# A change to a kernel

A Trainium2 kernel in Tile. Each change is traced through the code before it is run; then its result is given, and at the end why.

## The inputs

From the reference program:

~~~python
D_MODEL = 1024
BATCH = 1
SEQ = 512
DEPTH = 2
N_MIXERS = 4
EPS = 1e-6
Q_BLOCK = 128
D_FF = 4 * D_MODEL
DSA_HEADS = 8
DSA_HEAD_DIM = D_MODEL // DSA_HEADS
IDX_HEADS = 8
IDX_DIM = 64
TOPK_MAX = 256
DSA_IN = 3 * D_MODEL + IDX_HEADS * IDX_DIM + IDX_DIM + IDX_HEADS
CONV_WIDTH = 31
MLA_HEADS = 16
MLA_Q_LORA = 384
MLA_KV_LORA = 256
MLA_NOPE = 64
MLA_ROPE = 32
MLA_V = 64
ROPE_THETA = 10000.0
MLA_IN = MLA_Q_LORA + MLA_KV_LORA + MLA_ROPE
GDN_HEADS = 8
GDN_DK = 128
GDN_DV = 128
GDN_CONV = 4
GDN_CHUNK = 64
GDN_HK = GDN_HEADS * GDN_DK
GDN_HV = GDN_HEADS * GDN_DV
GDN_IN = 2 * GDN_HK + 2 * GDN_HV + 2 * GDN_HEADS
kernel_name = 'hybrid_dsa_conformer_mla_gdn_trunk'
_first_inputs = setup_inputs
_narrow_inputs = setup_inputs
~~~

The reference program's inputs, by name, type and shape:

~~~text
x: float32 [1, 512, 1024]
norm_mix_g: float32 [2, 1024]
norm_mlp_g: float32 [2, 1024]
final_g: float32 [1024]
mlp_w1: float32 [2, 1024, 4096]
mlp_w2: float32 [2, 4096, 1024]
dsa_w_in: float32 [1, 1024, 3656]
dsa_idx_k_g: float32 [1, 64]
dsa_idx_k_b: float32 [1, 64]
dsa_w_out: float32 [1, 1024, 1024]
conv_w_pw1: float32 [1, 1024, 2048]
conv_b_pw1: float32 [1, 2048]
conv_w_dw: float32 [1, 31, 1024]
conv_b_dw: float32 [1, 1024]
conv_ln_g: float32 [1, 1024]
conv_ln_b: float32 [1, 1024]
conv_w_pw2: float32 [1, 1024, 1024]
conv_b_pw2: float32 [1, 1024]
mla_w_in: float32 [0, 1024, 672]
mla_q_norm_g: float32 [0, 384]
mla_w_uq: float32 [0, 384, 1536]
mla_kv_norm_g: float32 [0, 256]
mla_w_ukv: float32 [0, 256, 2048]
mla_w_out: float32 [0, 1024, 1024]
gdn_w_in: float32 [0, 1024, 4112]
gdn_conv_w: float32 [0, 4, 3072]
gdn_a_log: float32 [0, 8]
gdn_dt_bias: float32 [0, 8]
gdn_o_norm_g: float32 [0, 128]
gdn_w_out: float32 [0, 1024, 1024]
~~~

## The kernel

This version passes the check below. Parts that the changes do not touch are left out, as marked.

~~~python
import math
from contextlib import ExitStack
import concourse.bass as bass
import concourse.tile as tile
from concourse import mybir
from concourse.masks import make_identity
from concourse._compat import with_exitstack
F32 = mybir.dt.float32
F32R = mybir.dt.float32r
# ... lines 10 to 15 stand in the diff
KC = D // P
NB = S // P
DFF = 4096
H = 8
IH = 8
ID = 64
TOPK = 128
TAPS = 31
PAD = TAPS - 1
EPS = 1e-6
# ... lines 26 to 38 stand in the diff
    tc: tile.TileContext,
    x, norm_mix_g, norm_mlp_g, final_g, mlp_w1, mlp_w2,
    dsa_w_in, dsa_idx_k_g, dsa_idx_k_b, dsa_w_out,
    conv_w_pw1, conv_b_pw1, conv_w_dw, conv_b_dw, conv_ln_g, conv_ln_b, conv_w_pw2, conv_b_pw2,
    out,
):
    nc = tc.nc
    const = ctx.enter_context(tc.tile_pool(name="const", bufs=1))
    resid = ctx.enter_context(tc.tile_pool(name="resid", bufs=1))
    wraw = ctx.enter_context(tc.tile_pool(name="wraw", bufs=2))
    tmp = ctx.enter_context(tc.tile_pool(name="tmp", bufs=3))
    acc = ctx.enter_context(tc.tile_pool(name="acc", bufs=4, space=PSUM))
    def rows(w):
        return w.rearrange("(k p) c -> p k c", p=P)
    def load(w, k0, kn, c0, cn):
        t = wraw.tile([P, kn, cn], F32, tag="wraw", name="wraw")
        nc.sync.dma_start(t, rows(w)[:, k0:k0 + kn, c0:c0 + cn])
        return t
    wsplit = []
    def split(src, eng=None, pool=None, tag="w", bufs=None):
        a, b = src.shape[1], src.shape[2]
        hi = (pool or wsplit[-1]).tile([P, a, b], F32R, tag=tag + "hi", name=tag + "hi", bufs=bufs)
        lo = (pool or wsplit[-1]).tile([P, a, b], F32R, tag=tag + "lo", name=tag + "lo", bufs=bufs)
        nc.scalar.activation(hi, src, AF.Copy)
        (eng or nc.vector).tensor_sub(lo, src, hi.bitcast(F32))
        return hi, lo
    def mm3(ps, wh, wl, xh, xl, start, stop):
        nc.tensor.matmul(ps, wh, xh, start=start, stop=False)
        nc.tensor.matmul(ps, wh, xl, start=False, stop=False)
# ... lines 68 to 94 stand in the diff
    ones = const.tile([P, P], F32, name="ones")
# ... lines 96 to 101 stand in the diff
                            pattern=[[-1, P]], channel_multiplier=1)
    mhalf = const.tile([P, 8], F32, name="mhalf")
    nc.gpsimd.memset(mhalf, -0.5)
    pm0 = const.tile([P, 2 * KC], F32, name="pm0")
    pv = const.tile([P, P], F32, name="pv")
    cw = const.tile([P, KC, TAPS], F32, name="cw")
    hT = [resid.tile([P, S], F32, name=f"hT{c}") for c in range(KC)]
    ghi = [resid.tile([P, S], F32R, name=f"ghi{c}") for c in range(KC)]
    glo = [resid.tile([P, S], F32R, name=f"glo{c}") for c in range(KC)]
    g2 = list(zip(ghi, glo))
    vecs = {}
    def vec(name, c=0):
        if name == "mix":
            return pm0[:, c:c + 1]
        return pv[:, vecs[name] + c:vecs[name] + c + 1]
    def scaled(c, g, src=None, cs=slice(0, S)):
        src = hT[c][:, cs] if src is None else src
        nc.scalar.activation(ghi[c][:, cs], src, AF.Copy, scale=g)
        nc.vector.scalar_tensor_tensor(glo[c][:, cs], src, g, ghi[c][:, cs].bitcast(F32),
                                       op0=OP.mult, op1=OP.subtract)
    def inv_root(ps, n, scale, name):
        v = tmp.tile([P, 8], F32, tag="small", name="v")
        nc.vector.tensor_scalar(v[:, :n], ps, scale, EPS, op0=OP.mult, op1=OP.add)
        r = tmp.tile([P, 8], F32, tag=name, name=name, bufs=1)
        nc.gpsimd.tensor_tensor(r[:, :n], v[:, :n], mhalf[:, :n], op=OP.pow)
        return r[:, :n]
    def broadcast(cols, n, ps):
        dg = tmp.tile([P, NB, P], F32, tag="sq", name="diag")
        for b in range(n):
            nc.vector.tensor_scalar(dg[:, b, :], ident, cols[:, b:b + 1], None, op0=OP.mult)
            nc.tensor.matmul(ps[:, b * P:(b + 1) * P], ones, dg[:, b, :], start=True, stop=True)
        t = tmp.tile([P, S], F32, tag="rmsb", name="rmsb", bufs=1)
        nc.scalar.activation(t[:, :n * P], ps[:, :n * P], AF.Copy)
        return t
    def rms_start():
        return [tmp.tile([P, S], F32, tag="ss", name="ss", bufs=1), {}]
    def rms_add(st, c, cs=slice(0, S)):
        sq = tmp.tile([P, S], F32, tag="sq", name="sq")
        nc.scalar.activation(sq[:, cs], hT[c][:, cs], AF.Square)
        ss, seen = st
        if cs.start not in seen:
            seen[cs.start] = sq
        elif seen[cs.start] is not None:
            nc.gpsimd.tensor_add(ss[:, cs], seen[cs.start][:, cs], sq[:, cs])
# ... lines 146 to 153 stand in the diff
    w_in = dsa_w_in[0]
    with tc.tile_pool(name="wsplit_att", bufs=5) as ws, \
            tc.tile_pool(name="att", bufs=1) as att, \
            tc.tile_pool(name="att_ps", bufs=2, space=PSUM) as att_ps:
        wsplit.append(ws)
        def lg():
            return att_ps.tile([P, S], F32, tag="lg", name="lg")
        def misc():
            return att_ps.tile([P, S], F32, tag="misc", name="misc")
        nkw = ID + IH
        ki_h = att.tile([P, S], F32R, name="ki_h")
        ki_l = att.tile([P, S], F32R, name="ki_l")
        wi = att.tile([P, NB, IH], F32, name="wi")
        score = [None] + [att.tile([P, (i + 1) * P], F32, name=f"score{i}") for i in range(1, NB)]
        def ev():
            return att.tile([P, S], F32, tag="ev", name="ev", bufs=3)
        with tc.tile_pool(name="setup", bufs=1) as setup:
            warm = setup.tile([P, 8], F32, name="warm")
            nc.scalar.activation(warm, mhalf, AF.Copy)
            vm = setup.tile([2 * KC, P], F32, name="vm")
# ... lines 174 to 177 left out
            for i in range(4):
                xs.append(setup.tile([P, NB, 2 * P], F32, name=f"xs{i}"))
                nc.sync.dma_start(xs[i], xv[:, :, i * 2 * P:(i + 1) * 2 * P])
                xw.append(setup.tile([P, 2, nx], F32, name=f"xw{i}"))
                nc.scalar.dma_start(xw[i], rows(w_in)[:, 2 * i:2 * i + 2, 3 * D:])
# ... lines 183 to 190 left out
            for name, a in (("mlp", norm_mlp_g), ("bpw1", conv_b_pw1), ("bdw", conv_b_dw), ("lng", conv_ln_g),
                            ("lnb", conv_ln_b), ("bpw2", conv_b_pw2)):
# ... lines 193 to 196 left out
            cwr = setup.tile([TAPS, D], F32, name="cwr")
            nc.sync.dma_start(cwr, conv_w_dw[0])
            pm_ps = misc()
            nc.tensor.transpose(pm_ps[:, :2 * KC], vm, ident[:2 * KC, :2 * KC])
            nc.vector.tensor_copy(pm0, pm_ps[:, :2 * KC])
            k_ps, q_ps = bank(), [bank(), bank()]
            def stream(k):
                hi, lo = split(xw[k // 2][:, k % 2:k % 2 + 1, 2 * P:], nc.gpsimd, setup, "xw", 2)
                hi, lo = hi[:, 0, :], lo[:, 0, :]
                first, last = k == 0, k == KC - 1
                mm3(k_ps[:nkw], hi[:, 2 * P:], lo[:, 2 * P:], ghi[k], glo[k], first, last)
                for j in range(2):
                    js = slice(j * P, (j + 1) * P)
                    mm3(q_ps[j][:, P:], hi[:, js], lo[:, js], ghi[k][:, P:], glo[k][:, P:], first, last)
            for c in range(KC):
                ps = misc()
                for b in range(NB):
                    nc.tensor.transpose(ps[:, b * P:(b + 1) * P],
                                        xs[c // 2][:, b, (c % 2) * P:(c % 2 + 1) * P], ident)
                scaled(c, vec("mix", c), ps)
                if c % 2:
                    nc.scalar.activation(hT[c], ps, AF.Copy)
                else:
                    nc.vector.tensor_copy(hT[c], ps)
# ... lines 221 to 229 left out
            for i in range(4):
                for b in range(NB):
                    sq = tmp.tile([P, S], F32, tag="sq", name="sq")
# ... lines 233 to 252 left out
            for b in range(NB):
                nc.vector.tensor_scalar(kc[:, b, :], kt[:, b, :ID], mu[:, b:b + 1], None, op0=OP.subtract)
            ksq = setup.tile([P, NB, ID], F32, tag="ksq", name="ksq")
            nc.vector.tensor_mul(ksq, kc, kc)
            var = setup.tile([P, NB], F32, tag="var", name="var")
            nc.vector.reduce_sum(var, ksq, axis=mybir.AxisListType.X)
            kr = inv_root(var, NB, 1.0 / ID, "kr")
            kn = ev().rearrange("p (b r d) -> p b r d", b=NB, r=2)
            kn_ps = misc()
            for b in range(NB):
                for r in range(2):
                    nc.vector.tensor_scalar(kn[:, b, r, :], kc[:, b, :], kr[:, b:b + 1], None, op0=OP.mult)
                nc.tensor.transpose(kn_ps[:, b * P:(b + 1) * P], kn[:, b].rearrange("p a d -> p (a d)"), ident)
            kif = ev()
            nc.vector.tensor_scalar(kif, kn_ps, vec("ikg"), vec("ikb"), op0=OP.mult, op1=OP.add)
            nc.scalar.activation(ki_h, kif, AF.Copy)
            nc.vector.tensor_sub(ki_l, kif, ki_h.bitcast(F32))
            def q_rest(j):
                q_ps.append(bank())
                for k2 in range(0, KC, 2):
                    hi, lo = split(xw[k2 // 2][:, :, (j - 2) * P:(j - 1) * P], None, setup, "xv", 2)
                    for z in range(2):
                        k = k2 + z
                        mm3(q_ps[j][:, P:], hi[:, z, :], lo[:, z, :], ghi[k][:, P:], glo[k][:, P:],
                            k == 0, k == KC - 1)
            q_rest(2)
            q_rest(3)
            cps = misc()
            for c in range(KC):
                nc.tensor.transpose(cps[:, c * 32:c * 32 + TAPS], cwr[:, c * P:(c + 1) * P], ident[:TAPS, :TAPS])
            nc.vector.tensor_copy(cw, cps[:, :KC * 32].rearrange("p (c t) -> p c t", t=32)[:, :, :TAPS])
        def evac2(ps, th, tl, cs=slice(0, S), eng=nc.vector):
            f = ev()[:, cs]
            nc.vector.tensor_mul(f, ps[:, cs], rrow[:, cs])
            nc.scalar.activation(th, f, AF.Copy)
            eng.tensor_sub(tl, f, th.bitcast(F32))
        with tc.tile_pool(name="heads", bufs=1) as heads:
            vps, vh, vl, v3, v_raw = [], [], [], [], []
            def v_part(half, ks):
                for k in ks:
                    if k == 0:
                        vps[:] = [bank(f"vps{b}") for b in range(NB)]
                    if k % 4 == 0:
                        v_raw[:] = [load(w_in, k, 4, 2 * D + half * S, S)]
                    hi, lo = split(v_raw[0][:, k % 4:k % 4 + 1, :], nc.gpsimd)
                    for b in range(NB):
                        tb = slice(b * P, (b + 1) * P)
                        mm3(vps[b], ghi[k][:, tb], glo[k][:, tb], hi[:, 0, :], lo[:, 0, :], k == 0, k == KC - 1)
            def v_end():
                vh.clear()
                vl.clear()
                v3.clear()
                for b in range(NB):
                    if b == NB - 1:
                        f = heads.tile([P, S], F32, tag="v3", name="v3")
                        nc.scalar.activation(f, vps[b], AF.Copy, scale=rcol[:, b:b + 1])
                        v3.append(f)
                        continue
                    f = ev()
                    nc.scalar.activation(f, vps[b], AF.Copy, scale=rcol[:, b:b + 1])
                    th = heads.tile([P, S], F32R, tag=f"vh{b}", name="vh")
                    tl = heads.tile([P, S], F32R, tag=f"vl{b}", name="vl")
                    nc.scalar.activation(th, f, AF.Copy)
                    nc.vector.tensor_sub(tl, f, th.bitcast(F32))
                    vh.append(th)
                    vl.append(tl)
            qk = {}
            pr = {"k": proj(w_in[:, D:2 * D], g2, eng=nc.gpsimd), "q": proj(w_in[:, :D], g2, eng=nc.gpsimd)}
            def slot(kind, h, part):
# ... lines 322 to 328 stand in the diff
                for j in range(IH // 2):
                    qh = idx.tile([P, S - P], F32R, tag="qh", name="qh", bufs=4)
                    ql = idx.tile([P, S - P], F32R, tag="ql", name="ql", bufs=4)
                    evac2(q_ps[j], qh, ql, slice(P, S))
                    qi.append((qh, ql))
                def scores(j):
                    qh, ql = qi[j]
                    for i in range(1, NB):
                        n = (i + 1) * P
                        for r in range(2):
                            h = (2 * j + r + IH // 2) % IH
                            rp = slice(r * ID, (r + 1) * ID)
                            q = slice((i - 1) * P, i * P)
                            sp = lg()
                            mm3(sp[:, :n], qh[rp, q], ql[rp, q], ki_h[rp, :n], ki_l[rp, :n], True, True)
                            w = wi[:, i, h:h + 1]
                            if j + r == 0:
                                nc.vector.tensor_scalar(score[i], sp[:, :n], 0.0, w, op0=OP.max, op1=OP.mult)
                            else:
                                rl = idx.tile([P, S], F32, tag="rl", name="rl", bufs=2)
                                nc.scalar.activation(rl[:, :n], sp[:, :n], AF.Relu)
                                nc.vector.scalar_tensor_tensor(score[i], rl[:, :n], w, score[i],
                                                               op0=OP.mult, op1=OP.add)
                def topk(rounds):
                    for _ in rounds:
                        m8s = []
                        for i in range(1, NB):
                            m8s.append(att.tile([P, 8], F32, tag=f"m8{i}", name="m8", bufs=2))
# ... lines 357 to 366 left out
                v_part(0, range(3, KC))
# ... lines 368 to 370 left out
                ahead = [(kind, 2 * z + r) for z in range(2) for kind in "kq" for r in range(2)]
                for r in range(0, TOPK // 8, 2):
                    qk_block(*ahead[r // 2])
                    topk(range(r, r + 2))
                for i in range(1, NB):
                    nc.vector.tensor_scalar(score[i], score[i], CUT, NEG, op0=OP.is_gt, op1=OP.mult)
                bias = [tri] + score[1:]
            with tc.tile_pool(name="att_p", bufs=2) as att_p:
                probs, oT = {}, {}
                def soft(h):
                    kh, kl = qk["k", h]
# ... lines 382 to 385 left out
                    for i in range(NB):
                        n = (i + 1) * P
                        q = slice(i * P, n)
                        lp = lg()
                        nw = max(n, 2 * P)
                        mm3(lp[:, :nw], qh[:, q], ql[:, q], kh[:, :nw], kl[:, :nw], True, True)
                        pt = att_p.tile([P, n], F32, tag=f"p{i}", name="p")
                        nc.vector.tensor_tensor_reduce(pt, lp[:, :n], bias[i], op0=OP.add, op1=OP.min,
                                                       scale=-(P ** -0.5), scalar=3.0e38, accum_out=nm[:, i:i + 1])
                        nc.scalar.activation(pt, pt, AF.Exp, bias=nm[:, i:i + 1], scale=-1.0,
                                             accum_out=sm[:, i:i + 1])
                        pm.append(pt)
# ... lines 398 to 402 left out
                def apply(h):
# ... lines 404 to 406 left out
                    for j in range(NB):
# ... lines 408 to 411 left out
                        if j < NB - 1:
                            th = att_p.tile([P, n], F32R, tag=f"pth{j}", name="pth", bufs=1)
                            tl = att_p.tile([P, n], F32R, tag=f"ptl{j}", name="ptl", bufs=1)
                            nc.scalar.activation(th, tp[:, :n], AF.Copy)
                            nc.vector.tensor_sub(tl, tp[:, :n], th.bitcast(F32))
                            mm3(op[:, j * P:], vh[j][:, hc], vl[j][:, hc], th, tl, j == 0, False)
                        else:
                            tf = att_p.tile([P, n], F32, tag="ptf", name="ptf", bufs=1)
                            nc.scalar.activation(tf, tp[:, :n], AF.Copy)
                            nc.tensor.matmul(op[:, j * P:], v3[0][:, hc], tf, start=False, stop=True)
                    if h < 4:
                        th = heads.tile([P, S], F32R, name=f"oh{h}")
                        tl = heads.tile([P, S], F32R, name=f"ol{h}")
                    else:
                        th, tl = slot("q", h, "h"), slot("q", h, "l")
                    nc.scalar.activation(th, op, AF.Copy)
                    nc.vector.tensor_sub(tl, op, th.bitcast(F32))
                    oT[h] = th, tl
                wo_raw, wo_ps, wo_units = {}, {}, {}
                def wo(j, ks):
                    for k in ks:
                        kh = k // 4
                        if kh not in wo_raw:
                            wo_raw[kh] = load(dsa_w_out[0], kh * 4, 4, 0, S)
                        if j not in wo_ps:
                            wo_ps[j] = bank()
                        if (j, kh) not in wo_units:
                            wo_units[j, kh] = split(wo_raw[kh][:, :, j * P:(j + 1) * P], nc.gpsimd)
                        hi, lo = wo_units[j, kh]
                        mm3(wo_ps[j], hi[:, k % 4, :], lo[:, k % 4, :], *oT[k], k == 0, k == KC - 1)
# ... lines 442 to 459 left out
                v_part(1, range(4, KC))
# ... lines 461 to 468 left out
                soft(7)
                wo(3, range(4))
                apply(6)
                apply(7)
                for j in range(4):
                    wo(j, (4, 5, 6))
                st = rms_start()
                def wo_end(c, ps):
                    nc.vector.tensor_add(hT[c], ps, hT[c])
                    scaled(c, vec("mlp", c))
                    rms_add(st, c)
                for j in range(4):
                    wo(j, (7,))
# ... lines 482 to 669 stand in the diff
        nc.scalar.dma_start(fg, final_g.rearrange("(o d) -> o d", o=1).to_broadcast([P, D]))
        y = [m2.tile([P, D], F32, name=f"y{b}") for b in range(NB)]
        ysq = m2.tile([P, NB, 2], F32, name="ysq")
        def residual():
            for b in range(NB):
                for half in range(2):
                    ps = m2_ps.tile([P, S], F32, tag="misc", name="rt")
                    for z in range(4):
                        c = 4 * half + z
                        nc.tensor.transpose(ps[:, z * P:(z + 1) * P], hT[c][:, b * P:(b + 1) * P], ident)
                    nc.scalar.activation(y[b][:, half * S:(half + 1) * S], ps, AF.Copy)
        def squares(b, half):
            sq = tmp.tile([P, S], F32, tag="sq", name="sq")
            nc.scalar.activation(sq, y[b][:, half * S:(half + 1) * S], AF.Square, accum_out=ysq[:, b, half:half + 1])
        def finish(b):
            s1 = m2.tile([P, 1], F32, tag="fs", name="fs", bufs=2)
            nc.vector.tensor_add(s1, ysq[:, b, 0:1], ysq[:, b, 1:2])
            r1 = inv_root(s1, 1, 1.0 / D, f"fr{b}")
            for half in range(2):
                hs = slice(half * S, (half + 1) * S)
                o = m2.tile([P, S], F32, tag="hr", name="fo", bufs=2)
                nc.vector.scalar_tensor_tensor(o, y[b][:, hs], r1, fg[:, hs], op0=OP.mult, op1=OP.mult)
# ... lines 692 to 698 stand in the diff
            for half in range(2):
                hs = slice(half * S, (half + 1) * S)
                last = g == NG - 1 and half == 1
                dps = [bank(f"dps{b}") for b in range(NB)]
                def mms(b, k, u):
                    tb = slice(b * P, (b + 1) * P)
                    mm3(dps[b], hid[k][0][:, tb], hid[k][1][:, tb], u[0][:, 0, :], u[1][:, 0, :],
                        k == 0, k == KC - 1)
                for k0 in (0, 4):
                    raw = load(w2, k0, 4, half * S, S)
                    units = []
                    for z in range(4):
                        u = split(raw[:, z:z + 1, :])
                        units.append(u)
                        if not (last and k0):
                            for b in range(NB):
                                mms(b, k0 + z, u)
                for b in range(NB):
                    if last:
# ... lines 718 to 720 left out
                    if g == NG - 1:
                        squares(b, half)
                    if last:
                        finish(b)
_INS = ['x', 'norm_mix_g', 'norm_mlp_g', 'final_g', 'mlp_w1', 'mlp_w2',
        'dsa_w_in', 'dsa_idx_k_g', 'dsa_idx_k_b', 'dsa_w_out',
        'conv_w_pw1', 'conv_b_pw1', 'conv_w_dw', 'conv_b_dw', 'conv_ln_g', 'conv_ln_b', 'conv_w_pw2', 'conv_b_pw2']
def kernel(**inputs):
# ... lines 729 to 733 left out
    for name in _INS:
        a = _np.ascontiguousarray(inputs[name])
        arrays[f"in_{name}_dram"] = a
        args.append(nc.dram_tensor(f"in_{name}_dram", a.shape, mybir.dt.from_np(a.dtype), kind="ExternalInput").ap())
    args.append(nc.dram_tensor("out_0_dram", (1, S, D), F32, kind="ExternalOutput").ap())
# ... lines 739 to 742 left out
~~~

## The check

Each version is built for the chip and then run in the instruction-level simulator with its race detector on. The run must end, and the outputs must be finite and agree with the reference within bounds. A version can fail by a data race, a semaphore race, a deadlock, NaN or inf, wrong values, a read of memory that it has not written, or a refusal by the build. The simulator fills memory that was never written with NaN and refuses most reads of bytes that still belong to an earlier tile. Tile gives a tile its slot at its first write; tiles of one tag take their slots in the order in which the code first writes them, while other ready work may be reordered; a deadlock over slots is found when the kernel is built.

## Change 1, to the kernel above

~~~diff
--- before.py
+++ after.py
@@ -10,6 +10,7 @@
 AF = mybir.ActivationFunctionType
 OP = mybir.AluOpType
 PSUM = bass.MemoryType.PSUM
+PE = mybir.EngineType.PE
 P = 128
 S = 512
 D = 1024
@@ -26,13 +27,20 @@
 NEG = -3.0e38
 TAKEN = -3.3e38
 CUT = -3.2e38
-PE_TAPS = (7, 7, 7, 7, 7, 7, 7, 7)
-POOL_TAPS = (11, 11, 11, 11, 11, 11, 11, 9)
-DIAGS = 14
-UNITS = 13
+TAPS0 = ((0, 14), (0, 14), (2, 13), (2, 13), (9, 12), (9, 12), (9, 12), (13, 9))
+TAPS1 = ((12, 8), (12, 8), (12, 8), (12, 8), (12, 8), (12, 8), (12, 8), (12, 8))
+DIAGS = 3
+UNITS = 14
 PROD = 3
-LATE = 2
-MEAN_LAG = 3
+FULL = 4
+EARLY = 4
+PER = 2
+HID = 10
+PILOT = 2
+KEEP = 4
+CHAINS = 2
+DG = 4
+AHEAD = 1
 @with_exitstack
 def kernel_body(
     ctx: ExitStack,
@@ -68,27 +76,31 @@
         nc.tensor.matmul(ps, wl, xh, start=False, stop=stop)
     def bank(name="mm"):
         return acc.tile([P, S], F32, tag="mm", name=name)
-    def proj(w, x2, order=(0, 1), eng=None):
+    def proj(w, x2, eng=None, off=0):
         raws = {}
-        def block(js, cs=slice(0, S), kept=None):
+        def unit(j, kh):
+            i = (j + off) // 2
+            j0, j1 = max(2 * i - off, 0), min(2 * i - off + 2, KC)
+            if i not in raws:
+                if len(raws) > 1:
+                    raws.pop(next(iter(raws)))
+                raws[i] = load(w, 0, KC, j0 * P, (j1 - j0) * P)
+            return split(raws[i][:, kh * 4:kh * 4 + 4, (j - j0) * P:(j - j0 + 1) * P], eng)
+        def block(js, cs=slice(0, S), kept=None, pss=None, ks=range(KC), first=True, last=True):
             kept = {} if kept is None else kept
-            pss = [bank() for _ in js]
-            for kh in order:
+            pss = pss or [bank() for _ in js]
+            for n, k in enumerate(ks):
+                kh = k // 4
                 for j in js:
-                    half, r = divmod(j, 2)
                     if (j, kh) not in kept:
-                        if half not in raws:
-                            if len(raws) > 1:
-                                raws.pop(next(iter(raws)))
-                            raws[half] = load(w, 0, KC, half * 2 * P, 2 * P)
-                        kept[j, kh] = split(raws[half][:, kh * 4:kh * 4 + 4, r * P:(r + 1) * P], eng)
-                for z in range(4):
-                    xh, xl = x2[kh * 4 + z]
-                    for j, ps in zip(js, pss):
-                        hi, lo = kept[j, kh]
-                        mm3(ps[:, cs], hi[:, z, :], lo[:, z, :], xh[:, cs], xl[:, cs],
-                            kh == order[0] and z == 0, kh == order[1] and z == 3)
-            return pss if len(pss) > 1 else pss[0]
+                        kept[j, kh] = unit(j, kh)
+                xh, xl = x2[k]
+                for j, ps in zip(js, pss):
+                    hi, lo = kept[j, kh]
+                    mm3(ps[:, cs], hi[:, k % 4, :], lo[:, k % 4, :], xh[:, cs], xl[:, cs],
+                        first and n == 0, last and n == len(ks) - 1)
+            return pss
+        block.unit = unit
         return block
     ident = const.tile([P, P], F32, name="ident")
     make_identity(nc, ident)
@@ -96,6 +108,8 @@
     nc.gpsimd.memset(ones, 1.0)
     ones_d = const.tile([P, P], F32, name="ones_d")
     nc.gpsimd.memset(ones_d, 1.0 / D)
+    ones_p = const.tile([P, P], F32, name="ones_p")
+    nc.gpsimd.memset(ones_p, 1.0 / (PILOT * P))
     tri = const.tile([P, P], F32, name="tri")
     nc.gpsimd.memset(tri, 0.0)
     nc.gpsimd.affine_select(out=tri, in_=tri, compare_op=OP.is_ge, fill=NEG, base=0,
@@ -146,8 +160,8 @@
             seen[cs.start] = None
         else:
             nc.gpsimd.tensor_add(ss[:, cs], ss[:, cs], sq[:, cs])
-    def rms_cols(st):
-        ps = bank("rms_ps")
+    def rms_cols(st, ps=None):
+        ps = ps or bank("rms_ps")
         for b in range(NB):
             nc.tensor.matmul(ps[:, b:b + 1], st[0][:, b * P:(b + 1) * P], ones[:, 0:1], start=True, stop=True)
         return inv_root(ps[:, :NB], NB, 1.0 / D, "rms")
@@ -322,7 +336,7 @@
                 return heads.tile([P, S], F32R, tag=f"{kind}{h % 4}{part}", name=f"{kind}{part}")
             def qk_block(kind, h):
                 th, tl = slot(kind, h, "h"), slot(kind, h, "l")
-                evac2(pr[kind]([h]), th, tl, eng=nc.gpsimd)
+                evac2(pr[kind]([h])[0], th, tl, eng=nc.gpsimd)
                 qk[kind, h] = th, tl
             with tc.tile_pool(name="idx", bufs=2) as idx:
                 qi = []
@@ -482,188 +496,214 @@
                     wo_end(j, wo_ps[j])
                 oproj = proj(dsa_w_out[0], [oT[h] for h in range(H)])
                 for c in range(4, KC):
-                    wo_end(c, oproj([c]))
-    def up_proj(w, rr, pool, st=None, order=(0, 1)):
-        block = proj(w, g2, order)
+                    wo_end(c, oproj([c])[0])
+    def up_proj(w, rr, pool, st=None, block=None, ahead=()):
+        block = block or proj(w, g2)
         hid = []
         def hidden(ps):
             r = pool.tile([P, S], F32, tag="hr", name="hr", bufs=2)
             nc.vector.scalar_tensor_tensor(r, ps, 0.0, rr[0], op0=OP.max, op1=OP.mult)
             f = pool.tile([P, S], F32, tag="hf", name="hf", bufs=2)
             nc.scalar.activation(f, r, AF.Square)
-            th = pool.tile([P, S], F32R, tag="hh", name="hh", bufs=12)
-            tl = pool.tile([P, S], F32R, tag="hl", name="hl", bufs=12)
+            th = pool.tile([P, S], F32R, tag="hh", name="hh", bufs=HID)
+            tl = pool.tile([P, S], F32R, tag="hl", name="hl", bufs=HID)
             nc.scalar.activation(th, r, AF.Square)
             nc.vector.tensor_sub(tl, f, th.bitcast(F32))
             hid.append((th, tl))
-        ahead = 0
+        done = 0
         if st is not None:
-            first = [block([0])]
+            first = list(ahead) or block([0])
             cols = rms_cols(st)
-            first.append(block([1]))
+            first += block([1]) if len(first) < 2 else []
             rr[:] = [broadcast(cols, NB, bank("bc"))]
             for ps in first:
                 hidden(ps)
-            ahead = 2
-        for j in range(ahead, KC):
-            hidden(block([j]))
+            done = 2
+        for j in range(done, KC):
+            hidden(block([j])[0])
         return hid
     NG = DFF // D
-    ws_ctx = ExitStack()
-    wsplit.append(ws_ctx.enter_context(tc.tile_pool(name="wsplit_mid", bufs=UNITS)))
+    aproj = proj(conv_w_pw1[0][:, :D], g2, off=1)
+    gproj = proj(conv_w_pw1[0][:, D:], g2, off=1)
+    pw1, pw1_kept = [], ({}, {})
+    def pw1_first(k):
+        for i, p in enumerate((aproj, gproj)):
+            if k == 0:
+                pw1_kept[i].update(((0, kh), p.unit(0, kh)) for kh in range(2))
+            ps = p([0], kept=pw1_kept[i], pss=pw1[i:i + 1], ks=(k,), first=k == 0, last=k == KC - 1)
+            if k == 0:
+                pw1.extend(ps)
+    wsplit.append(ctx.enter_context(tc.tile_pool(name="wsplit_mid", bufs=UNITS)))
     with tc.tile_pool(name="mlp", bufs=1) as mlp:
         rr = []
-        for g in range(NG):
+        for g in range(NG - 1):
             hid = up_proj(mlp_w1[0][:, g * D:(g + 1) * D], rr, mlp, st if g == 0 else None)
             down = proj(mlp_w2[0][g * D:(g + 1) * D, :], hid)
-            if g == NG - 1:
-                st = rms_start()
             for c in range(KC):
-                ps = down([c])
-                nc.vector.tensor_add(hT[c], ps, hT[c])
-                if g == NG - 1:
-                    scaled(c, vec("mix", KC + c))
-                    rms_add(st, c)
+                nc.vector.tensor_add(hT[c], down([c])[0], hT[c])
+        hid = up_proj(mlp_w1[0][:, DFF - D:], rr, mlp)
+        down = proj(mlp_w2[0][DFF - D:, :], hid)
+        st = rms_start()
+        with tc.manual_schedule(engines={PE}):
+            for c in range(KC):
+                nc.vector.tensor_add(hT[c], down([c])[0], hT[c])
+                scaled(c, vec("mix", KC + c))
+                rms_add(st, c)
+                if c:
+                    pw1_first(c - 1)
+            aps = aproj([1], kept=pw1_kept[0], ks=range(4), last=False)
+            pw1_first(KC - 1)
+            ps = bank("rms_ps")
+            cols = rms_cols(st, ps)
+            aproj([1], kept=pw1_kept[0], pss=aps, ks=range(4, KC), first=False)
+            rr = [broadcast(cols, NB, ps)]
     HS = S // 2
     halves = [slice(0, HS), slice(HS, S)]
     with tc.tile_pool(name="cv", bufs=1) as cv, \
             tc.tile_pool(name="cv_ps", bufs=2, space=PSUM) as cv_ps:
-        vs = [cv.tile([P, S], F32, name=f"v{c}") for c in range(KC)]
-        mean_e = cv.tile([P, S], F32, name="mean_e")
-        rr = []
+        us = [cv.tile([P, PAD + S], F32, name=f"u{c}") for c in range(KC)]
+        for u in us:
+            nc.gpsimd.memset(u[:, :PAD], 0.0)
+        vs = [u[:, :S] for u in us]
         with tc.tile_pool(name="cv_t", bufs=2) as cv_t:
-            cwh = cv.tile([P, KC, TAPS], F32R, name="cwh")
-            cwl = cv.tile([P, KC, TAPS], F32, name="cwl")
-            nc.vector.tensor_copy(cwh, cw)
-            nc.vector.tensor_sub(cwl, cw, cwh.bitcast(F32))
-            cwhf = cwh.bitcast(F32)
-            aproj = proj(conv_w_pw1[0][:, :D], g2)
-            gproj = proj(conv_w_pw1[0][:, D:], g2)
-            def gated(c, aps, gps, cs=slice(0, S), g=None):
-                us = slice(0 if cs.start == 0 else PAD + cs.start, PAD + cs.stop)
-                if g is None:
-                    u = cv_t.tile([P, PAD + S], F32, tag="u", name="u", bufs=3)
-                    uh = cv_t.tile([P, PAD + S], F32R, tag="uh", name="uh")
-                    ul = cv_t.tile([P, PAD + S], F32R, tag="ul", name="ul")
-                    nc.gpsimd.memset(u[:, :PAD], 0.0)
-                    dg = []
-                    for t in range(PE_TAPS[c]):
-                        dh = cv_t.tile([P, P], F32R, tag="dh", name="dh", bufs=DIAGS)
-                        dl = cv_t.tile([P, P], F32R, tag="dl", name="dl", bufs=DIAGS)
-                        nc.scalar.activation(dh, ident, AF.Copy, scale=cwhf[:, c, t:t + 1])
-                        nc.scalar.activation(dl, ident, AF.Copy, scale=cwl[:, c, t:t + 1])
-                        dg.append((dh, dl))
-                    cps = cv_ps.tile([P, S], F32, tag="conv", name="conv", bufs=3)
-                    pa = cv_t.tile([P, S], F32, tag="pa", name="pa")
-                    g = u, uh, ul, dg, cps, pa
-                u, uh, ul, *_ = g
+            def cbank():
+                return cv_ps.tile([P, S], F32, tag="conv", name="pw2")
+            def gated(c, aps, gps):
                 tg = cv_t.tile([P, S], F32, tag="tg", name="tg")
-                nc.vector.tensor_mul(tg[:, cs], gps[:, cs], rr[0][:, cs])
-                nc.scalar.activation(tg[:, cs], tg[:, cs], AF.Sigmoid, bias=vec("bpw1", KC + c))
-                ta = cv_t.tile([P, S], F32, tag="ta", name="ta")
-                nc.vector.tensor_mul(ta[:, cs], aps[:, cs], rr[0][:, cs])
-                nc.vector.scalar_tensor_tensor(u[:, PAD + cs.start:PAD + cs.stop], ta[:, cs], vec("bpw1", c), tg[:, cs],
-                                               op0=OP.add, op1=OP.mult)
-                nc.scalar.activation(uh[:, us], u[:, us], AF.Copy)
-                nc.vector.tensor_sub(ul[:, us], u[:, us], uh[:, us].bitcast(F32))
-                return g
-            def taps(c, g, cs):
-                u, uh, ul, dg, cps, pa = g
-                def sh(a, t):
-                    return a[:, cs.start + t:cs.stop + t]
-                for t, (dh, dl) in enumerate(dg):
-                    mm3(cps[:, cs], dh, dl, sh(uh, t), sh(ul, t), t == 0, t == len(dg) - 1)
-                p0, d0 = PE_TAPS[c], PE_TAPS[c] + POOL_TAPS[c]
-                nc.scalar.activation(pa[:, cs], sh(u, p0), AF.Identity, bias=vec("bdw", c), scale=cw[:, c, p0:p0 + 1])
-                for t in range(p0 + 1, d0):
-                    pt = cv_t.tile([P, S], F32, tag="pt", name="pt", bufs=PROD)
-                    nc.scalar.activation(pt[:, cs], sh(u, t), AF.Copy, scale=cw[:, c, t:t + 1])
-                    nc.gpsimd.tensor_add(pa[:, cs], pa[:, cs], pt[:, cs])
-                for t in range(d0, TAPS):
-                    nc.vector.scalar_tensor_tensor(cps[:, cs], sh(u, t), cw[:, c, t:t + 1], cps[:, cs],
-                                                   op0=OP.mult, op1=OP.add)
-                nc.vector.tensor_add(vs[c][:, cs], cps[:, cs], pa[:, cs])
-            def mean_part(cc, cs):
-                ps = cv_ps.tile([P, S], F32, tag="mean", name="mean", bufs=1)
-                for c in cc:
-                    nc.tensor.matmul(ps[:, cs], ones_d, vs[c][:, cs], start=(c == cc[0]), stop=(c == cc[-1]))
-                    yield ps
+                nc.vector.tensor_mul(tg, gps, rr[0])
+                nc.scalar.activation(tg, tg, AF.Sigmoid, bias=vec("bpw1", KC + c))
+                ta = cv_t.tile([P, S], F32, tag="ta", name="ta", bufs=1)
+                nc.vector.tensor_mul(ta, aps, rr[0])
+                nc.vector.scalar_tensor_tensor(us[c][:, PAD:], ta, vec("bpw1", c), tg, op0=OP.add, op1=OP.mult)
+            pilot = cv.tile([P, S], F32, name="pilot")
+            def taps(c, cs, npe, npool):
+                u, v = us[c], vs[c][:, cs]
+                n = cs.stop - cs.start
+                d0 = npe + npool
+                def sh(t):
+                    return u[:, cs.start + t:cs.stop + t]
+                def wt(t):
+                    return cw[:, c, t:t + 1]
+                if npe:
+                    cps = cv_ps.tile([P, S], F32, tag="conv", name="conv")[:, :n]
+                    for t0 in range(0, npe, DG):
+                        m = min(DG, npe - t0)
+                        dg = cv_t.tile([P, DG, P], F32, tag="dg", name="dg", bufs=DIAGS)
+                        nc.vector.tensor_mul(dg[:, :m], ident.unsqueeze(1).to_broadcast([P, m, P]),
+                                             cw[:, c, t0:t0 + m].unsqueeze(2).to_broadcast([P, m, P]))
+                        for t in range(t0, t0 + m):
+                            nc.tensor.matmul(cps, dg[:, t - t0, :], sh(t), start=t == 0, stop=t == npe - 1)
+                pa = cv_t.tile([P, S], F32, tag="pa", name="pa", bufs=CHAINS)[:, :n]
+                nc.scalar.activation(pa, sh(npe), AF.Identity, bias=vec("bdw", c), scale=wt(npe))
+                for t in range(npe + 1, d0):
+                    pt = cv_t.tile([P, S], F32, tag="pt", name="pt", bufs=PROD)[:, :n]
+                    nc.scalar.activation(pt, sh(t), AF.Copy, scale=wt(t))
+                    nc.gpsimd.tensor_add(pa, pa, pt)
+                va = cv_t.tile([P, S], F32, tag="va", name="va", bufs=CHAINS)[:, :n]
+                if c < PILOT:
+                    nc.vector.tensor_scalar(va, sh(d0), wt(d0), None, op0=OP.mult)
+                else:
+                    nc.vector.scalar_tensor_tensor(va, sh(d0), wt(d0), pilot[:, cs], op0=OP.mult, op1=OP.subtract)
+                for t in range(d0 + 1, TAPS):
+                    nc.vector.scalar_tensor_tensor(va, sh(t), wt(t), va, op0=OP.mult, op1=OP.add)
+                if npe:
+                    nc.vector.tensor_add(va, va, cps)
+                nc.vector.tensor_add(v, va, pa)
+            cols_ps = cv_ps.tile([P, S], F32, name="cols", bufs=1)[:, :2 * NB * KC]
+            cols_ps = cols_ps.rearrange("p (i b c) -> p i b c", i=2, b=NB)
+            pilot_ps = cv_ps.tile([P, S], F32, name="pilot_ps", bufs=1)
+            def stat(c, cs):
+                if c < PILOT:
+                    nc.tensor.matmul(pilot_ps, ones_p, vs[c], start=c == 0, stop=c == PILOT - 1)
+                    if c < PILOT - 1:
+                        return
+                    nc.scalar.activation(pilot, pilot_ps, AF.Copy)
+                    for z in range(PILOT):
+                        nc.vector.tensor_sub(vs[z], vs[z], pilot)
+                for z in range(PILOT) if c < PILOT else (c,):
+                    sq = tmp.tile([P, S], F32, tag="sq", name="sq")
+                    nc.scalar.activation(sq[:, cs], vs[z][:, cs], AF.Square)
+                    for i, t in ((0, vs[z]), (1, sq))[z < PILOT:]:
+                        for b in range(cs.start // P, cs.stop // P):
+                            nc.tensor.matmul(cols_ps[:, i, b, z:z + 1], t[:, b * P:(b + 1) * P], ones_d[:, 0:1],
+                                             start=True, stop=True)
             def norm(cs):
-                nb = (cs.stop - cs.start) // P
-                for ps in mean_part(range(KC - LATE, KC), cs):
-                    pass
-                mean = cv_t.tile([P, S], F32, tag="ta", name="mean_t")
-                nc.vector.tensor_add(mean[:, cs], ps[:, cs], mean_e[:, cs])
-                var_ps = bank("var")
+                b0, nb = cs.start // P, HS // P
+                st = cv_t.tile([P, 2, nb], F32, tag="st", name="st")
+                nc.vector.reduce_sum(st[:, 0], cols_ps[:, 0, b0:b0 + nb, PILOT:], axis=mybir.AxisListType.X)
+                nc.vector.reduce_sum(st[:, 1], cols_ps[:, 1, b0:b0 + nb, :], axis=mybir.AxisListType.X)
+                d2 = cv_t.tile([P, nb], F32, tag="d2", name="d2")
+                nc.vector.tensor_mul(d2, st[:, 0], st[:, 0])
+                nc.vector.tensor_sub(d2, st[:, 1], d2)
+                lr = inv_root(d2, nb, 1.0, "lr")
+                ps = bank("lnb")
+                dg = tmp.tile([P, NB, P], F32, tag="sq", name="diag")
+                for i, t in enumerate((st[:, 0], lr)):
+                    for b in range(nb):
+                        nc.vector.tensor_scalar(dg[:, i * nb + b, :], ident, t[:, b:b + 1], None, op0=OP.mult)
+                        nc.tensor.matmul(ps[:, (i * nb + b) * P:(i * nb + b + 1) * P], ones, dg[:, i * nb + b, :],
+                                         start=True, stop=True)
+                dr = cv_t.tile([P, S], F32, tag="ta", name="dr", bufs=1)
+                nc.scalar.activation(dr, ps, AF.Copy)
                 for c in range(KC):
-                    nc.vector.tensor_sub(vs[c][:, cs], vs[c][:, cs], mean[:, cs])
-                    sq = tmp.tile([P, S], F32, tag="sq", name="sq")
-                    nc.scalar.activation(sq[:, cs], vs[c][:, cs], AF.Square)
-                    nc.tensor.matmul(var_ps[:, cs], ones_d, sq[:, cs], start=(c == 0), stop=(c == KC - 1))
-                vr1 = cv.tile([P, S], F32, tag="vr1", name="vr1")
-                nc.scalar.activation(vr1[0:1, cs], var_ps[0:1, cs], AF.Copy)
-                ps = bank("vt")
-                for b in range(nb):
-                    nc.tensor.matmul(ps[:, b:b + 1], vr1[0:1, cs.start + b * P:cs.start + (b + 1) * P],
-                                     ones[0:1, 0:1], start=True, stop=True)
-                lr = broadcast(inv_root(ps[:, :nb], nb, 1.0, "lr"), nb, bank("bc"))
-                for c in range(KC):
-                    nc.vector.tensor_mul(vs[c][:, cs], vs[c][:, cs], lr[:, :nb * P])
-                    nc.scalar.activation(vs[c][:, cs], vs[c][:, cs], AF.Silu, bias=vec("lnb", c), scale=vec("lng", c))
-                    nc.scalar.activation(ghi[c][:, cs], vs[c][:, cs], AF.Copy)
-                    nc.vector.tensor_sub(glo[c][:, cs], vs[c][:, cs], ghi[c][:, cs].bitcast(F32))
-            before, held = None, []
-            means = mean_part(range(KC - LATE), slice(0, S))
+                    v = vs[c][:, cs]
+                    nc.vector.tensor_sub(v, v, dr[:, :HS])
+                    nc.vector.tensor_mul(v, v, dr[:, HS:])
+                    nc.scalar.activation(v, v, AF.Silu, bias=vec("lnb", c), scale=vec("lng", c))
+                    nc.scalar.activation(ghi[c][:, cs], v, AF.Copy)
+                    nc.vector.tensor_sub(glo[c][:, cs], v, ghi[c][:, cs].bitcast(F32))
+            def first(c):
+                cs = slice(0, S) if c < FULL else halves[0]
+                taps(c, cs, *TAPS0[c])
+                stat(c, cs)
             for c in range(KC):
-                late = c >= KC - LATE
-                cs = halves[0] if late else slice(0, S)
-                ka, kg = ({}, {}) if late else (None, None)
-                aps = aproj([c], cs, ka)
-                if c == 0:
-                    cols = rms_cols(st)
-                gps = gproj([c], cs, kg)
-                if c == 0:
-                    rr.append(broadcast(cols, NB, bank("bc")))
-                g = gated(c, aps, gps, cs)
-                if before is not None:
-                    taps(*before)
-                if c > MEAN_LAG:
-                    mp = next(means)
-                before = c, g, cs
-                if late:
-                    held.append((c, g, ka, kg))
-            taps(*before)
-            for mp in means:
-                pass
-            nc.scalar.activation(mean_e, mp, AF.Copy)
+                gated(c, *(pw1 if c == 0 else (aps if c == 1 else aproj([c])) + gproj([c])))
+                if c:
+                    first(c - 1)
+            first(KC - 1)
+            def second(c):
+                taps(c, halves[1], *TAPS1[c])
+                stat(c, halves[1])
+            for c in range(FULL, EARLY):
+                second(c)
             norm(halves[0])
-            cs = halves[1]
-            for c, g, ka, kg in held:
-                gated(c, aproj([c], cs, ka), gproj([c], cs, kg), cs, g)
-                taps(c, g, cs)
             st = rms_start()
             pw2 = proj(conv_w_pw2[0], g2)
             def pw2_end(j, ps, cs):
-                nc.vector.scalar_tensor_tensor(hT[j][:, cs], ps[:, cs], vec("bpw2", j), hT[j][:, cs],
+                nc.vector.scalar_tensor_tensor(hT[j][:, cs], ps, vec("bpw2", j), hT[j][:, cs],
                                                op0=OP.add, op1=OP.add)
                 rms_add(st, j, cs)
+            def pw2_run(js, cs, kept, banks=(bank, bank, bank, bank)):
+                pss = pw2(js, cs, kept, [f() for f in banks[:len(js)]])
+                for j, ps in zip(js, pss):
+                    pw2_end(j, ps[:, cs], cs)
             kept = {}
-            for js in ((0, 1, 2, 3), (4,), (5,), (6,), (7,)):
-                pss = pw2(js, halves[0], kept)
-                for j, ps in zip(js, pss if len(js) > 1 else [pss]):
-                    pw2_end(j, ps, halves[0])
-                if js[0] == 0:
-                    norm(halves[1])
-            for kh in range(2):
-                kept.pop((0, kh))
-            for js in ((1, 2, 3, 4), (5,), (6,), (7,), (0,)):
-                pss = pw2(js, halves[1], kept)
-                for j, ps in zip(js, pss if len(js) > 1 else [pss]):
-                    pw2_end(j, ps, halves[1])
-    ws_ctx.close()
-    wsplit.append(ctx.enter_context(tc.tile_pool(name="wsplit_last", bufs=5)))
-    for c in range(KC):
-        scaled(c, vec("mlp", KC + c))
+            pw2_run((0, 1, 2, 3), halves[0], kept)
+            c = EARLY
+            for j in range(4, KC):
+                while c < KC and c < EARLY + (j - 3) * PER:
+                    second(c)
+                    c += 1
+                if j <= KEEP:
+                    kept.clear()
+                pw2_run((j,), halves[0], kept)
+            for c in range(c, KC):
+                second(c)
+            for c in range(KC):
+                scaled(c, vec("mlp", KC + c), cs=halves[0])
+            up = proj(mlp_w1[1][:, :D], g2)
+            ukept, ahead = {}, []
+            for j in range(2):
+                ahead += up([j], halves[0], ukept, [bank()])
+            norm(halves[1])
+            pw2_run((4, 5, 6, 7), halves[1], kept, (bank, cbank, bank, cbank))
+            kept.clear()
+            pw2_run((0, 1), halves[1], kept)
+            pw2_run((2, 3), halves[1], kept, (cbank, cbank))
+            for c in (4, 5, 6, 7, 0, 1, 2, 3):
+                scaled(c, vec("mlp", KC + c), cs=halves[1])
+            for j in range(2):
+                up([j], halves[1], ukept, ahead[j:j + 1], (4, 5, 6, 7, 0, 1, 2, 3))
     with tc.tile_pool(name="m2", bufs=1) as m2, \
             tc.tile_pool(name="m2_ps", bufs=2, space=PSUM) as m2_ps:
         fg = m2.tile([P, D], F32, name="fg")
@@ -692,7 +732,7 @@
                 (nc.scalar if half else nc.sync).dma_start(out[0, b * P:(b + 1) * P, hs], o)
         rr = []
         for g in range(NG):
-            hid = up_proj(mlp_w1[1][:, g * D:(g + 1) * D], rr, m2, st if g == 0 else None)
+            hid = up_proj(mlp_w1[1][:, g * D:(g + 1) * D], rr, m2, *((st, up, ahead) if g == 0 else ()))
             if g == 0:
                 residual()
             w2 = mlp_w2[1][g * D:(g + 1) * D, :]
~~~

### Trace

1. Hunks in order.
- `PE`, tap splits, `UNITS` 14, `HID` 10, pilot and split constants.
- `proj`: `unit`, offset `off`, resumable `block`, which returns a list.
- `ones_p` = 1/256, 512 B in `const`.
- `rms_cols` accepts a bank; `qk_block` and `oproj` take `[0]`.
- `up_proj` accepts `block` and `ahead`; `hh`/`hl` get 10 slots.
- `pw1_first` starts pw1 inside the last down loop under `tc.manual_schedule`; `wsplit_mid` stays open to the end.
- The convolution writes in place into `us`; layer-norm statistics go through `pilot` and `cols_ps`.
- pw2 and the next up projection run by halves; `wsplit_last` is removed.

2. `unit` with `off=1`. j=0: i=0, columns 0:1. j=1,2: i=1, 1:3. j=5,6: i=3, 5:7. j=7: i=4, `j1=min(9,8)=8`. The largest load stays 8 KiB. With `off=0` the old pairing results. `qk_block`, `oproj`, `down` and `hidden(block([j])[0])` unwrap the list.

3. `wraw`, 2 slots. Does a held raw block a load? At c=1 `down` has split raw 0 fully before `pw1_first(0)`, which splits both `kh` of a-raw 0 and then of g-raw 0. a-raw 1 is held until `aproj([2])`, g-raw 1 until `gproj([2])`: two live, no third load between. In pw2, `(0,1,2,3)` holds raws 0 and 1; later `(0,1)` finds `raws={2,3}` and reloads 0. The count never exceeds two.

4. `mm` banks, 4 slots, manual section. At k=0 `pw1[0:1]` and `pw1[1:2]` are empty, so each takes a new bank. Two banks remain for `down`. After c=7, `aps` and `rms_ps` take these; `rms_ps` needs only the `tensor_add` of down 7. `pw1_first(c-1)` needs `scaled(c-1)`, which depends on earlier PE work only, so the fixed PE order has no cycle. `broadcast(cols, NB, ps)` overwrites `ps` only after `cols`, which derives from reading it. `gproj([1])` gets that bank after the `rmsb` copy. The definition of `manual_schedule`, and the truth value of a tile in `ps or bank(...)`, are not printed.

5. Accumulation flags. pw1: start at k=0, stop at k=7, own banks. `aps`: k 0..3 with `last=False`, k 4..7 with `first=False`; no other matmul touches that bank between. `ahead[j]`: the half 0 group closes, then half 1 starts in the same bank. The Trainium skill, "PSUM — Partial Sum Buffer", states that a starting matmul clears bits and not data, so columns 0:256 survive until `hidden`. The same covers `cols_ps`, where every matmul has `start=True, stop=True`.

6. In-place convolution. `vs[c] = u[:, :S]`; tap t reads `cs.start+t : cs.stop+t`. Does the first half destroy input of the second? Half 0 reads 0:286 and writes 0:256; half 1 reads 256:542. `norm(halves[0])` also writes 0:256 only, so the ranges are disjoint. For c<4 the write `tensor_add(v, va, pa)` follows every tap through `va`, `pa`, `cps`. Columns 0:30 come from the memset, 30:542 from `gated`.

7. Tap coverage. (0,14): `pa` 0..13, `va` 14..30. (13,9): PE 0..12 in groups 4,4,4,1, `pa` 13..21, `va` 22..30. (12,8): 0..11, 12..19, 20..30. All 31 taps occur once, bias once in `pa`. GpSimd touches `pa`, `pt`, `u` in SBUF only; `tensor_add(va, va, cps)` has one PSUM input.

8. Statistics. `pilot` is the per-token mean of chunks 0 and 1 (256 channels, weight 1/256), written in `stat(1)` before `taps(2)` reads it. Chunks 0,1 subtract it directly; chunks 2..7 get `sh*wt - pilot`. The shifted sum over chunks 0,1 is zero, so `st[:, 0]` over `PILOT:` with weight 1/D is the full shifted mean, and the unwritten columns i=0, c<2 are never read. `d2` = mean square minus squared mean. For blocks 0,1 all eight chunks are written by `first`. For blocks 2,3, chunks 0..3 come from `first` and 4..7 from `second` (j=4: c=4,5; j=5: c=6,7), ahead of `norm(halves[1])`. `dr` holds the mean in 0:256 and `lr` in 256:512, all four blocks of `ps` written.

9. `ghi`/`glo` contents. Half 0: `norm` writes after all pw1 blocks; pw2 j=0..7 read; `scaled` overwrites after j=7; `up` reads. Half 1: `norm`, pw2 4..7, 0,1, 2,3, then `scaled`, then `up`. `block([2])` later sees both halves scaled. Each reader meets the intended value.

10. Tail slots. `mm`: two `ahead`, `lnb` freed by the `dr` copy, then pw2 4 and 6, then 0 and 1 after `pw2_end`. `conv` (2): 5 and 7, then 2 and 3. In `up_proj`: two `ahead`, `rms_ps`, `bc` make four. Units: `kept` is cleared at j=4 only, so 8 units stay, plus 4 in `ukept`: 12 of 14, and the 8 are freed before `(0,1)` needs four. In the manual section 4 held units plus 2 or 4 are live. `ta` (1): `dr` follows the last `gated`. `sq` (3): one held by `rms_add` for a single trip. `hh`/`hl`: 8 live of 10.

11. PSUM in `cv`: `acc` 4 + `conv` 2 + `cols` 1 + `pilot_ps` 1 = 8 banks, exactly the total.

12. SBUF, last phase, where 14 units replace 5. Bytes per partition: `const` 6×512+32+64+992 = 4160; `resid` 49152; `wraw` 16384; `tmp` 6144+2048+2048+96+224 = 10560; units 14×4096 = 57344; subtotal 137600. `m2`: `fg` 4096, `y` 16384, `hr` 4096, `hf` 4096, `hh`+`hl` 40960, small 96 = 69728. Total 207328. The Trainium skill, "SBUF — State Buffer", gives about 208 KiB usable, 212992, leaving about 5.6 KB. The `cv` phase adds about 46 KB to the subtotal. The attention phase grows by 512 B; its total cannot be formed, since lines are left out.

13. Weighing. No certain fault appears in values, slots, banks or space. Open risks are build-side: `manual_schedule`, the two broadcast operands of the `dg` product, and the narrow SBUF margin. The riskiest new access is the in-place write into `us[c]`, closed by `sh(t)` starting at `cs.start` = 256 for the second half while the first writes `vs[c][:, cs]` = 0:256. The version is expected to pass.

Verdict before the run: it passes the check (chance of passing: 77 in 100).

### Result

The version passed the check.

## Why change 1 passed

A near version deadlocked:

~~~text
DeadlockException: Deadlock detected!
Tile wraw_5102 (needed by I-5103, InstDMACopy from kernel.py::62) is waiting for a slot of tag 'wraw' (without tag= or offset=, a tile's tag is its name) of pool 'wraw' (bufs=2); all of that tag's slots are held by wraw_5082, wraw_5092.
If the tiles on a line above must be live at the same time, raise bufs= for their tag or give some of them another tag.
  line 771, in kernel: with tile.TileContext(nc, schedule_with_timeline_sim=True) as tc:
~~~

From that version to this one (the hunks that bear on the fault; 5 others are left out):

~~~diff
--- before.py
+++ after.py
@@ -76,6 +77,14 @@
     def bank(name="mm"):
         return acc.tile([P, S], F32, tag="mm", name=name)
-    def proj(w, x2, eng=None):
+    def proj(w, x2, eng=None, off=0):
         raws = {}
+        def unit(j, kh):
+            i = (j + off) // 2
+            j0, j1 = max(2 * i - off, 0), min(2 * i - off + 2, KC)
+            if i not in raws:
+                if len(raws) > 1:
+                    raws.pop(next(iter(raws)))
+                raws[i] = load(w, 0, KC, j0 * P, (j1 - j0) * P)
+            return split(raws[i][:, kh * 4:kh * 4 + 4, (j - j0) * P:(j - j0 + 1) * P], eng)
         def block(js, cs=slice(0, S), kept=None, pss=None, ks=range(KC), first=True, last=True):
             kept = {} if kept is None else kept
@@ -519,9 +524,11 @@
         return hid
     NG = DFF // D
-    aproj = proj(conv_w_pw1[0][:, :D], g2)
-    gproj = proj(conv_w_pw1[0][:, D:], g2)
+    aproj = proj(conv_w_pw1[0][:, :D], g2, off=1)
+    gproj = proj(conv_w_pw1[0][:, D:], g2, off=1)
     pw1, pw1_kept = [], ({}, {})
     def pw1_first(k):
         for i, p in enumerate((aproj, gproj)):
+            if k == 0:
+                pw1_kept[i].update(((0, kh), p.unit(0, kh)) for kh in range(2))
             ps = p([0], kept=pw1_kept[i], pss=pw1[i:i + 1], ks=(k,), first=k == 0, last=k == KC - 1)
             if k == 0:
@@ -530,20 +537,25 @@
     with tc.tile_pool(name="mlp", bufs=1) as mlp:
         rr = []
-        for g in range(NG):
+        for g in range(NG - 1):
             hid = up_proj(mlp_w1[0][:, g * D:(g + 1) * D], rr, mlp, st if g == 0 else None)
             down = proj(mlp_w2[0][g * D:(g + 1) * D, :], hid)
-            if g == NG - 1:
-                st = rms_start()
             for c in range(KC):
-                ps = down([c])[0]
-                nc.vector.tensor_add(hT[c], ps, hT[c])
-                if g == NG - 1:
-                    scaled(c, vec("mix", KC + c))
-                    rms_add(st, c)
-                    if c >= AHEAD:
-                        pw1_first(c - AHEAD)
-            if g == NG - 1:
-                for k in range(KC - AHEAD, KC):
-                    pw1_first(k)
+                nc.vector.tensor_add(hT[c], down([c])[0], hT[c])
+        hid = up_proj(mlp_w1[0][:, DFF - D:], rr, mlp)
+        down = proj(mlp_w2[0][DFF - D:, :], hid)
+        st = rms_start()
+        with tc.manual_schedule(engines={PE}):
+            for c in range(KC):
+                nc.vector.tensor_add(hT[c], down([c])[0], hT[c])
+                scaled(c, vec("mix", KC + c))
+                rms_add(st, c)
+                if c:
+                    pw1_first(c - 1)
+            aps = aproj([1], kept=pw1_kept[0], ks=range(4), last=False)
+            pw1_first(KC - 1)
+            ps = bank("rms_ps")
+            cols = rms_cols(st, ps)
+            aproj([1], kept=pw1_kept[0], pss=aps, ks=range(4, KC), first=False)
+            rr = [broadcast(cols, NB, ps)]
     HS = S // 2
     halves = [slice(0, HS), slice(HS, S)]
~~~

The tightest place is tag `wraw`, `bufs=2`, shared by three projections once `pw1_first(c - 1)` runs between `down([c])` calls. The rule that a load needs a free slot and that tiles of one tag (the split units) are first written in code order comes from the check's description and the message; besides, a slot frees after its last reader.

In the near version the first raw of each pw1 projection covered blocks 0 and 1 and was split on demand. At c=1 (`AHEAD` taken as 1, as in change 1), `pw1_first(0)` loaded one raw each for `aproj` and `gproj` and split only `kh`=0. Their next splits (k=4, then block 1) stand behind the splits of `down([2])`, which need a third raw. The message shows this shape: `wraw_5102` waits while `wraw_5082` and `wraw_5092` hold both slots; in code order the waiting tile is the raw of `down([2])` and the two holders are the pw1 raws of `aproj` and `gproj`.

Two edits close it. `off=1` gives j=0 `j0, j1` = 0, 1, so that raw holds block 0 alone. `pw1_kept[i].update(((0, kh), p.unit(0, kh)) for kh in range(2))` splits both halves at k=0, so both slots free before `down([2])`. The next pw1 raw loads at `aproj([1], ...)`, after `down([7])`. Either edit alone: not run; by the code a later split would still hold each raw.

The trace in hindsight. Step 3 decided it, with step 2's `off=1` ranges: both `kh` of the first raw of `aproj` and of `gproj` are split at k=0, and their next raws load after `down([7])`, so two `wraw` slots suffice. Step 13 ranked the in-place `us[c]` write as the riskiest new access; the near version broke on `wraw` slots instead. Step 4 rested on the unprinted `manual_schedule` and on the truth value in `ps or bank(...)`; step 12's `tmp` sum counts printed tags only, and its attention total was left open. The result settles that the build accepts `manual_schedule`, the broadcast operands of the `dg` product and the SBUF totals. It settles nothing about the chip.

To carry over. When a projection's k-steps are interleaved into another projection's loop and both load through one two-slot tag, find the last reader of every loaded tile and count the tiles still held at each later load. A tile split on demand stays held until its last split, which may stand behind work that needs the slot.
